# A change to a kernel

A Trainium2 kernel in Tile. Each change is traced through the code before it is run; then its result is given, and at the end why.

## The inputs

From the reference program:

~~~python
D_MODEL = 1024
BATCH = 1
SEQ = 512
DEPTH = 1
LN_EPS = 1e-5
RMS_EPS = 1e-6
GLA_HEADS = 4
GLA_DK = D_MODEL // 2
GLA_DV = D_MODEL
GLA_HK = GLA_DK // GLA_HEADS
GLA_HV = GLA_DV // GLA_HEADS
GLA_GATE_RANK = 16
GLA_TAU = 16.0
GLA_CHUNK = 64
MLA_HEADS = 8
MLA_Q_RANK = 384
MLA_KV_RANK = 256
MLA_NOPE = 128
MLA_ROPE = 64
MLA_V = 128
MLA_QK = MLA_NOPE + MLA_ROPE
ROPE_THETA = 10000.0
Q_BLOCK = 128
D_FF = 4 * D_MODEL
N_BRANCH = 2
DEEPNORM_ALPHA = (2.0 * DEPTH) ** 0.25
DEEPNORM_BETA = (8.0 * DEPTH) ** -0.25
IN_SPLITS = (GLA_DK, GLA_DK, GLA_DV, GLA_DV, GLA_GATE_RANK, MLA_Q_RANK, MLA_KV_RANK + MLA_ROPE, N_BRANCH * D_MODEL)
D_IN = sum(IN_SPLITS)
kernel_name = 'hybrid_gla_mla_deepnorm_block'
~~~

The reference program's inputs, by name, type and shape:

~~~text
x: float32 [1, 512, 1024]
positions: int32 [1, 512]
ln_in_g: float32 [1024]
ln_in_b: float32 [1024]
w_in: float32 [1, 1024, 5840]
w_gla_a2: float32 [1, 16, 512]
b_gla_a2: float32 [1, 512]
gla_norm_g: float32 [1, 1024]
w_o_gla: float32 [1, 1024, 1024]
q_a_norm_g: float32 [1, 384]
w_q_b: float32 [1, 384, 1536]
kv_a_norm_g: float32 [1, 256]
w_kv_b: float32 [1, 256, 2048]
w_o_mla: float32 [1, 1024, 1024]
b_gate: float32 [1, 2048]
w_out: float32 [1, 1024, 1024]
ln1_g: float32 [1, 1024]
ln1_b: float32 [1, 1024]
w_ff1: float32 [1, 1024, 4096]
w_ff2: float32 [1, 4096, 1024]
ln2_g: float32 [1, 1024]
ln2_b: float32 [1, 1024]
~~~

## The kernel

This version passes the check below. Parts that the changes do not touch are left out, as marked.

~~~python
import math
from contextlib import ExitStack
import numpy as np
import concourse.bass as bass
import concourse.tile as tile
from concourse import mybir
from concourse._compat import with_exitstack
F32 = mybir.dt.float32
F32R = mybir.dt.float32r
BF = mybir.dt.bfloat16
I32 = mybir.dt.int32
U8 = mybir.dt.uint8
# ... lines 13 to 15 left out
P = 128
T = 512
D = 1024
NT = T // P
NK = D // P
# ... lines 21 to 23 left out
HV = 256
# ... lines 25 to 27 left out
NOPE = 128
ROPE = 64
HQ = NOPE + ROPE
DFF = 4 * D
ALPHA = 2.0 ** 0.25
C_Q, C_K, C_V, C_R, C_A, C_G = 0, 512, 1024, 2048, 3072, 3792
LAT = 720
LQ = 16
# ... lines 36 to 46 left out
def tile_hybrid_block(ctx: ExitStack, tc: tile.TileContext, I, out, dbg=None):
    nc = tc.nc
    dbg = dbg or {}
    consts = ctx.enter_context(tc.tile_pool(name="consts", bufs=1))
    pa = ctx.enter_context(tc.tile_pool(name="pa", bufs=32))
    pb = ctx.enter_context(tc.tile_pool(name="pb", bufs=22))
    sm = ctx.enter_context(tc.tile_pool(name="sm", bufs=4))
    pm = ctx.enter_context(tc.tile_pool(name="pm", bufs=4, space=bass.MemoryType.PSUM))
    px = ctx.enter_context(tc.tile_pool(name="px", bufs=4, space=bass.MemoryType.PSUM))
    pd = ctx.enter_context(tc.tile_pool(name="pd", bufs=1, space=bass.MemoryType.DRAM))
    uid = [0]
    def nm(s):
        uid[0] += 1
        return f"{s}_{uid[0]}"
    TAG_C = ('h0', 'qn', 'PT1', 'res', 'bc', 'T1', 'T2')
    TAG_W = {'wraw': 3, 'whi': 2, 'wlo': 2}
    def A(shape, dt=F32, n="a"):
        tag, bufs = ("C", 8) if n in TAG_C else (n, TAG_W[n]) if n in TAG_W else ("A", 24)
        return pa.tile(shape, dt, tag=tag, bufs=bufs, name=nm(n))
    def B(shape, dt=F32, n="b"):
# ... lines 67 to 72 stand in the diff
        return px.tile(list(shape), dt, tag="px", name=nm(n))
    def f(ap):
        return ap.bitcast(F32)
    act = nc.scalar.activation
    vtt = nc.vector.tensor_tensor
    vts = nc.vector.tensor_scalar
    stt = nc.vector.scalar_tensor_tensor
    gtt = nc.gpsimd.tensor_tensor
    mm = nc.tensor.matmul
    def bcast_row(name):
        t = A([P, D], F32, "bc")
        src = I[name]
        nc.scalar.dma_start(t, bass.AP(tensor=src.tensor, offset=src.offset, ap=[[0, P], [1, D]]))
        return t
    def split(src, hi, lo, scale=None):
        if scale is None:
            act(hi, src, AF.Copy)
            return vtt(lo, src, f(hi), op=ALU.subtract)
        else:
            act(hi, src, AF.Copy, scale=scale)
            return stt(lo, src, scale, f(hi), op0=ALU.mult, op1=ALU.subtract)
    ca = consts.tile([P, PACK_A], F32, name="ca")
    nc.scalar.dma_start(ca, I["c_pack_a"])
    xt = []
    def load_x(*tts):
        for tt in tts:
# ... lines 99 to 103 left out
    ident = ca[:, 0:P]
    g_in = ca[:, P:P + NK]
    b_in = ca[:, P + NK:P + 2 * NK]
# ... lines 107 to 111 left out
    stream = []
    st = {"dma": 0, "spl": 0, "gates": ()}
    DMA_AHEAD, SPLIT_AHEAD = 2, 1
    def plan(name, c0, n, k_lo=0, k_hi=None, heads=None, res=False, per=2):
        w = I[name]
        K = w.shape[0] // P
        k_hi = K if k_hi is None else k_hi
        idx = []
        for k0 in range(k_lo, k_hi, per):
            nk = min(per, k_hi - k0)
            if heads is None:
                src = w.rearrange("(k p) n -> p k n", p=P)
                dmas = [(slice(0, nk), src[:, k0:k0 + nk, c0:c0 + n], None)]
            else:
                hw, h0, nh = heads
                src = w.rearrange("(k p) (h c) -> p k h c", p=P, c=hw)
                cw = n // nh
                dmas = [(kk, src[:, k0 + kk, h0:h0 + nh, c0:c0 + cw], cw) for kk in range(nk)]
            idx.append(len(stream))
            stream.append({"dmas": dmas, "nk": nk, "n": n, "res": res})
        return {"idx": idx, "nk": k_hi - k_lo, "per": per}
    def pump(i):
        while st["dma"] < min(len(stream), i + 1 + DMA_AHEAD):
            e = stream[st["dma"]]
            st["dma"] += 1
            if "src" in e:
                continue
            raw = A([P, e["nk"], T * 2 // e["nk"]], F32, "wraw")
            for sl, src, cw in e["dmas"]:
                dst = raw[:, sl, :e["n"]]
                if cw is not None:
                    dst = dst.rearrange("p (h c) -> p h c", c=cw)
                nc.sync.dma_start(dst, src)
            e["raw"] = raw
        while st["spl"] < min(len(stream), i + 2 + SPLIT_AHEAD):
            e = stream[st["spl"]]
            if st["spl"] > i + e.get("ahead", SPLIT_AHEAD) and not e["res"]:
                break
            nk, n = e["nk"], e["n"]
            hi, lo = [A([P, nk, T * 2 // nk], F32R, w) for w in HOME["a" if e["res"] else e.get("home", "w")]]
            raw = e["src"]() if "src" in e else e.pop("raw")
            with ExitStack() as gates:
                for g in st["gates"]:
                    gates.enter_context(tc.issue_after(g.ins))
                st["ins"] = act(hi[:, :nk, :n], raw[:, :nk, :n], AF.Copy)
                vtt(lo[:, :nk, :n], raw[:, :nk, :n], f(hi[:, :nk, :n]), op=ALU.subtract)
            st["gates"] = ()
            e["w"] = (hi, lo)
            st["spl"] += 1
    def weights(pl, k):
# ... lines 162 to 164 left out
        hi, lo = stream[i]["w"]
        return hi[:, k % per, :], lo[:, k % per, :]
    active = []
    def spawn(g):
        active.append(g)
        return g
# ... lines 171 to 176 left out
    def tick(width):
        for g in list(active[:width or WID[0]]):
            step(g)
    def finish(*gs):
        while any(g in active for g in gs):
            for g in list(active):
                if g in gs:
                    step(g)
    def part(x, i, c):
        return x[i][:, c] if isinstance(x, tuple) else x[:, i, c]
    def gemm_fm(pl, xs, n, evac, width=None, toks=slice(0, T), accs=None, guard=None):
        na = n // P
        accs = accs or [MM() for _ in range(na)]
        for k in range(pl["nk"]):
            hi, lo = weights(pl, k)
            xh, xl = part(xs[k], 0, toks), part(xs[k], 1, toks)
            first, last = k == 0, k == pl["nk"] - 1
            for a in range(na):
                c = slice(a * P, (a + 1) * P)
                o = accs[a][:, toks]
                mm(o, hi[:, c], xh, start=first, stop=False)
                mm(o, hi[:, c], xl, start=False, stop=False)
                mm(o, lo[:, c], xh, start=False, stop=last)
            if not last:
                tick(width)
        if guard:
            guard()
        if evac is not None:
            for a in range(na):
                evac(a, accs[a])
                if a == na // 2 - 1:
                    pump(pl["idx"][-1] + 1)
        tick(width)
        return accs
    def gemm_tm(pls, xs, n, evac, width=None, tts=range(NT), guard=None, ks=None, accs=None, new=None, fine=False):
        accs = {} if accs is None else accs
        share = n <= 256 and len(pls) == 1 and len(tts) == NT
        nk = pls[0]["nk"]
        for k in ks or range(nk):
            ws = [weights(pl, k) for pl in pls]
            first, last = k == 0, k == nk - 1
            for tt in tts:
                c = slice(tt * P, (tt + 1) * P)
                xh, xl = xs[k][:, 0, c], xs[k][:, 1, c]
                for j, (hi, lo) in enumerate(ws):
                    if first:
                        if share and tt % 2:
                            accs[tt, j] = accs[tt - 1, j][:, 256:]
                        else:
                            accs[tt, j] = (new or MM)()
                    o = accs[tt, j][:, :n]
                    opens = first and not (share and tt % 2)
                    mm(o, xh, hi[:, :n], start=opens, stop=False, skip_group_check=share)
                    mm(o, xh, lo[:, :n], start=False, stop=False, skip_group_check=share)
                    mm(o, xl, hi[:, :n], start=False, stop=last, skip_group_check=share)
                if fine:
                    tick(width)
            if not last and not fine:
                tick(width)
        if evac is None:
            return accs
        if guard:
            guard()
        todo = [(tt, j) for tt in tts for j in range(len(pls))]
        for i, (tt, j) in enumerate(todo):
            evac(tt, j, accs[tt, j])
# ... lines 243 to 249 stand in the diff
    for i in range(2):
# ... lines 251 to 272 stand in the diff
        PL["kn", pr] = plan("w_kv_b", 0, 2 * P, heads=(2 * P, 2 * pr, 2))
        PL["mv", pr] = plan("w_kv_b", P, 2 * P, heads=(2 * P, 2 * pr, 2))
    PL["yg", 0] = plan("w_o_gla", 0, T)
    plan_pair(0)
    PL["yg", 1] = plan("w_o_gla", T, T)
    plan_pair(1)
    plan_pair(2)
    plan_pair(3)
    for mb in range(2):
        PL["ym", mb] = plan("w_o_mla", mb * T, T)
    def plan_zip(key, specs):
        pls = [{"idx": [], "nk": 8, "per": 2} for _ in specs]
        for k0 in range(0, 8, 2):
            for j, (name, c0, kb, res) in enumerate(specs):
                pls[j]["idx"] += plan(name, c0, T, kb + k0, kb + k0 + 2, res=res)["idx"]
        PL[key] = pls
# ... lines 289 to 294 left out
    for ci in range(FC):
# ... lines 296 to 298 left out
        if ci < FC - 1:
            plan_src(("f2", ci), [(op, hf) for op, hf, _ in WIN], HOMES)
# ... lines 301 to 303 left out
    def ln_rows(src, dst, mv, on_act=False):
        bst = S([P, 2, 6], F32, "bst")
        for j in range(2):
            nc.vector.bn_stats(bst[:, j, :], src[:, j * T:(j + 1) * T])
        nc.vector.bn_aggr(mv, bst)
        vts(mv[:, 1:2], mv[:, 1:2], LN_EPS, None, op0=ALU.add)
        gtt(mv[:, 1:2], mv[:, 1:2], mhalf[:, 0:1], op=ALU.pow)
        if on_act:
            nmr = S([P, 1], F32, "nmr")
            stt(nmr, mv[:, 0:1], -1.0, mv[:, 1:2], op0=ALU.mult, op1=ALU.mult)
# ... lines 314 to 320 stand in the diff
                outs.append(A([P, 2, T], F32R, n) if n == "h0" else (B([P, T], F32R, n), B([P, T], F32R, n)))
# ... lines 322 to 333 stand in the diff
                act(tmp, p[:, :256], AF.Identity, scale=g[:, k:k + 1], bias=b[:, k:k + 1])
            else:
                vts(tmp, p[:, :256], g[:, k:k + 1], b[:, k:k + 1], op0=ALU.mult, op1=ALU.add)
            hd = vtt(lo, tmp, f(hi), op=ALU.subtract)
            if n == "h1":
# ... lines 339 to 349 stand in the diff
    act(identb, ident, AF.Copy)
    cb = consts.tile([P, PACK_B], F32, name="cb")
    nc.scalar.dma_start(cb, I["c_pack_b"])
    cut = np.cumsum([0, 3, 2, NK, GH, 2 * NK, NK, NK, P, 32]).tolist()
    qag, kvg, glg, bga, bgt, ln1g, ln1b, neg, invf = [cb[:, cut[i]:cut[i + 1]] for i in range(9)]
    posi = consts.tile([P, NT], I32, name="posi")
    nc.scalar.dma_start(posi, I["positions"].rearrange("(t p) -> p t", p=P))
    lmask = consts.tile([P, len(LEVELS), 64], U8, name="lmask")
    lmi = B([P, len(LEVELS), 64], I32, "lmi")
    nc.scalar.dma_start(lmi, I["c_lmask"])
    wa2 = B([80, T], F32, "wa2")
# ... lines 361 to 374 stand in the diff
        ang = B([P, NT, 32], F32, "ang")
        for tt in range(NT):
            vts(ang[:, tt, :], invf, posf[:, tt:tt + 1], None, op0=ALU.mult)
        yield
        angs = []
        for sh in (0.0, 0.25):
            kq = B([P, NT, 32], F32, "kq")
            vts(kq, ang, 1.0 / (2.0 * math.pi), sh, op0=ALU.mult, op1=ALU.add)
            vts(kq, kq, MAGIC, None, op0=ALU.add)
            vts(kq, kq, MAGIC, None, op0=ALU.subtract)
            r = B([P, NT, 32], F32, "rr")
            stt(r, kq, -TWO_PI_1, ang, op0=ALU.mult, op1=ALU.add)
            stt(r, kq, -TWO_PI_2, r, op0=ALU.mult, op1=ALU.add)
            stt(r, kq, -TWO_PI_3, r, op0=ALU.mult, op1=ALU.add)
            vts(r, r, sh * 2.0 * math.pi, PI_F, op0=ALU.add, op1=ALU.min)
            vts(r, r, -PI_F, None, op0=ALU.max)
            angs.append(r)
            yield
        act(sn2[:, :, 32:], angs[0], AF.Sin)
        act(cs2[:, :, :32], angs[1], AF.Sin)
        nc.vector.tensor_copy(cs2[:, :, 32:], cs2[:, :, :32])
        vts(sn2[:, :, :32], sn2[:, :, 32:], -1.0, None, op0=ALU.mult)
        yield
    def rope(src, cs, sn, dst, tmp, tmp2):
        vtt(tmp, src, cs, op=ALU.mult)
# ... lines 400 to 406 stand in the diff
                lat[a] = A([P, LAT], F32, "lat")
            if (a + i) % 2 == 0:
# ... lines 409 to 417 stand in the diff
        QK[a] = A([P, 2, T], F32, "qk")
        act(QK[a][:, 1, :], ps, AF.Copy, scale=P ** -0.5)
    def ev_k(a, ps):
        nc.vector.tensor_copy(QK[a][:, 0, :], ps)
    qlT, ckT, GL, KKs = [], [], [], []
    aT = B([80, T], F32R, "aT")
    wa = B([80, T], F32R, "wa")
    def rms_T(c0, n, g, outs):
        ss = S([P, NT], F32, "ss")
        for tt in range(NT):
            j = B([P, T], F32, "sqj")
            with tc.issue_after(st["ins"].ins):
                act(j[:, :n], lat[tt][:, c0:c0 + n], AF.Square, accum_out=ss[:, tt:tt + 1])
        vts(ss, ss, 1.0 / n, RMS_EPS, op0=ALU.mult, op1=ALU.add)
        rs = S([P, NT], F32, "rs")
        gtt(rs, ss, mhalf[:, :NT], op=ALU.pow)
        yield
        for tt in range(NT):
            vts(lat[tt][:, c0:c0 + n], lat[tt][:, c0:c0 + n], rs[:, tt:tt + 1], None, op0=ALU.mult)
        yield
        for k in range(n // P):
            p = PX()
            for tt in range(NT):
                nc.tensor.transpose(p[:, tt * P:(tt + 1) * P], lat[tt][:, c0 + k * P:c0 + (k + 1) * P], ident)
# ... lines 442 to 448 stand in the diff
        for tt in range(NT):
            nc.tensor.transpose(p[:16, tt * P:(tt + 1) * P], lat[tt][:, 0:16], ident)
        act(wa, wa2, AF.Copy)
        vtt(wa[64:80], wa2[64:80], f(wa[64:80]), op=ALU.subtract)
        act(aT, wa2, AF.Copy, scale=0.0)
        yield
        for i in (0, 2):
            act(aT[32 * i:32 * i + 16], p[:16, :], AF.Copy)
        at = B([16, T], F32, "at")
        vtt(at, p[:16, :], f(aT[0:16]), op=ALU.subtract)
# ... lines 459 to 461 left out
        for h in range(GH):
# ... lines 463 to 467 left out
            vts(g, z, bga[:, h:h + 1], 0.0, op0=ALU.add, op1=ALU.min)
            azs.append(az)
            GL.append(g)
            if h % 2 == 1:
                yield
        with tc.issue_after(last.ins):
            for h in range(GH):
                last = act(azs[h], azs[h], AF.Exp, scale=-1.0)
        yield
        with tc.issue_after(last.ins):
            for h in range(GH):
                last = act(azs[h], azs[h], AF.Ln, bias=1.0)
        t_ln[0] = last
        for h in range(GH):
# ... lines 482 to 491 stand in the diff
        kt1 = B([P, NT, ROPE], F32, "kt1")
        kt2 = B([P, NT, ROPE], F32, "kt2")
        for tt in range(NT):
            rope(lat[tt][:, LKR:LKR + ROPE], cs2[:, tt, :], sn2[:, tt, :], kr[:, tt, :], kt1[:, tt, :], kt2[:, tt, :])
        yield
        krh = B([P, NT, 2, ROPE], F32R, "krh")
        krl = B([P, NT, 2, ROPE], F32R, "krl")
        nc.gpsimd.memset(f(krl[:, :, 1, :]), 0.0)
        for i in range(2):
            act(krh[:, :, i, :], kr, AF.Copy)
        vtt(krl[:, :, 0, :], kr, f(krh[:, :, 0, :]), op=ALU.subtract)
        yield
        KK = A([P, 2, T], F32R, "KK")
        p = PX(dt=F32R)
        for tt in range(NT):
            nc.tensor.transpose(p[:, tt * P:(tt + 1) * P], krh[:, tt].rearrange("p a b -> p (a b)"), identr)
        act(KK[:, 0, :], f(p), AF.Copy)
        p = PX(dt=F32R)
        for tt in range(NT):
            nc.tensor.transpose(p[:, tt * P:(tt + 1) * P], krl[:, tt].rearrange("p a b -> p (a b)"), identr)
        yield
        act(KK[:, 1, :], f(p), AF.Copy)
        KKs.append(KK)
    def lr(t2, s):
        v = t2[:, 0, :]
        return bass.AP(tensor=v.tensor, offset=v.offset, ap=[v.ap[0], [2 * s, T // (2 * s)], [T + s, 2], [1, s]])
    def pairs(v, s):
        return v.rearrange("p (n two s) -> p n two s", two=2, s=s)
# ... lines 520 to 624 stand in the diff
    def gla_levels(h):
        qk = QK[h]
        QK[h] = None
        rp = A([P, 2, T], F32, "rp")
        nc.vector.tensor_copy(rp[:, 1, :], GL[h])
        nc.gpsimd.memset(rp[:, 0, :], 0.0)
        SD = B([P, NT, P], F32, "SD")
        SDf = SD.rearrange("p t i -> p (t i)")
        s128 = s256 = None
        def advance(s):
            Rv, Pv = pairs(rp[:, 0, :], s), pairs(rp[:, 1, :], s)
            n = T // (2 * s)
            gtt(Rv[:, :, 0, :], Rv[:, :, 0, :], Pv[:, :, 1, s - 1:s].to_broadcast([P, n, s]), op=ALU.add)
            gtt(Pv[:, :, 1, :], Pv[:, :, 1, :], Pv[:, :, 0, s - 1:s].to_broadcast([P, n, s]), op=ALU.add)
# ... lines 639 to 664 left out
        for i in range(2):
            t2 = slice(2 * i * P, 2 * (i + 1) * P)
# ... lines 667 to 715 left out
    def gla_out(h):
# ... lines 717 to 725 left out
        vh, vl = Vh[h]
        ss = S([P, NT], F32, "gss")
        ps = []
# ... lines 729 to 741 left out
        rs = S([P, NT], F32, "grs")
# ... lines 743 to 761 left out
    scale = HQ ** -0.5
    def mla_qr(g):
        qst = []
        def ev_qr(a, j, ps):
            src = ps[:, :4 * ROPE].rearrange("p (h c) -> p h c", c=ROPE)
            csb = cs2[:, a, None, :].to_broadcast([P, 4, ROPE])
            snb = sn2[:, a, None, :].to_broadcast([P, 4, ROPE])
            t1 = B([P, 4, ROPE], F32, "rt1")
            t2 = B([P, 4, ROPE], F32, "rt2")
            rope(src, csb, snb, t1, t1, t2)
            q2 = B([P, 4, 2, ROPE], F32R, "q2")
            split(t1, q2[:, :, 0, :], q2[:, :, 1, :], scale=scale)
            qst.append(q2)
        gemm_tm([PL["qr", g]], qlT, 4 * ROPE, ev_qr)
        def tr():
            for h in range(4):
                p = PX(dt=F32R)
                for tt in range(NT):
                    nc.tensor.transpose(p[:, tt * P:(tt + 1) * P], qst[tt][:, h].rearrange("p a b -> p (a b)"), identr)
                yield
                q = B([P, T], F32R, "QS")
                act(q, f(p), AF.Copy)
                QS[4 * g + h] = q
        return spawn(tr())
    def mla_pair(pr):
        vt = [None] * NT
# ... lines 788 to 794 left out
            def e(a, ps):
                dst[a] = A([P, 2, T], F32R, "qn")
                split(ps, dst[a][:, 0, :], dst[a][:, 1, :], scale=sc)
# ... lines 798 to 800 left out
        return ([spawn(mla_head(2 * pr + a, a, qn[a], kn[a], vt)) for a in range(2)],
                lambda guard=None: gemm_tm([PL["mv", pr]], ckT, 256, ev_v, guard=guard))
    def mla_head(h, hl, qn, kn, vt):
        for _ in range((0 if h == MH - 1 else STAG) * hl):
# ... lines 805 to 845 left out
        for j in range(NT):
            c = slice(hl * P, (hl + 1) * P)
            vh, vl = vt[j][:, 0, c], vt[j][:, 1, c]
            if j == 0:
                ph, pl, od = PT0[:, 0, :], PT0[:, 1, :], o
            elif j == 1:
                ph, pl, od = PT1[:, 0, :384], PT1[:, 1, :384], o[:, 128:]
            elif j == 2:
                ph, pl, od = PT2[:, 0, :], PT2[:, 1, :], o[:, 256:]
            else:
                ph, pl, od = PT1[:, 0, 384:], PT1[:, 1, 384:], o[:, 384:]
            mm(od, vh, ph, start=j == 0, stop=False)
            mm(od, vh, pl, start=False, stop=False)
            mm(od, vl, ph, start=False, stop=j == NT - 1)
        yield
        om = A([P, 2, T], F32R, "omT")
        st["om"] = split(o, om[:, 0, :], om[:, 1, :])
        omT[h] = om
    def ln_in1():
        for i in range(4):
            if i == 0:
                load_x(2)
            if i == 2:
                load_x(3)
            yield
        with tc.issue_after(last_in.ins):
# ... lines 872 to 878 stand in the diff
        if hf == 1:
            finish(t_ln1)
            t_prep = spawn(prep())
# ... lines 882 to 892 stand in the diff
            yield from gla_levels(h)
            lv[h] = True
    def lane_out():
        for h in range(GH):
            yield from gla_out(h)
    t_lv, t_out = spawn(lane_levels()), spawn(lane_out())
    def levels_upto(h):
# ... lines 900 to 938 stand in the diff
                tick(2)
            return omT[h]
    omT_lazy = Lazy()
    finish(*t_gla)
    WID[0] = 2
    y_gla(0)
    WID[0] = 4
    t0, mv = mla_pair(0)
    mv()
    y_gla(1)
    t1, mv = mla_pair(1)
    mv(lambda: finish(*t0))
    t2, mv = mla_pair(2)
# ... lines 952 to 958 stand in the diff
            t = A([P, D], F32, "res")
            nc.sync.dma_start(t, I["x"][tt * P:(tt + 1) * P, :])
            res.append(t)
            yield
        bg, bb = bcast_row("ln_in_g"), bcast_row("ln_in_b")
        yield
        act(bg, bg, AF.Copy, scale=ALPHA)
        act(bb, bb, AF.Copy, scale=ALPHA)
        yield
        while len(mT) < NK:
            yield
        for tt in range(NT):
            t = res[tt]
            with tc.issue_after(st["om"].ins):
                stt(t, t, mvin[:, tt, 0:1], bg, op0=ALU.subtract, op1=ALU.mult)
                stt(t, t, mvin[:, tt, 1:2], bb, op0=ALU.mult, op1=ALU.add)
            yield
    def ev_res(a, j, ps):
        vtt(res[a][:, j * T:(j + 1) * T], ps, res[a][:, j * T:(j + 1) * T], op=ALU.add)
    acc01 = {}
# ... lines 979 to 985 stand in the diff
            mv = S([P, 2], F32, "mv")
            ln_rows(res[tt], res[tt], mv)
        yield
        for k, _ in enumerate(ln_transpose(res, ln1g, ln1b, h1T, hf, n="h1")):
            if k % 2:
                yield
    gemm_tm(PL["out"], mT, T, ev_res, tts=(0, 1), ks=range(4, NK), accs=acc01)
    finish(t_res)
    t_ln = spawn(ln1(0))
    gemm_tm(PL["out"], mT, T, ev_res, tts=(2, 3), fine=True)
    finish(t_ln)
    st["gates"] = st["ln"]
    t_ln = spawn(ln1(1))
    accs = gemm_fm(PL["f1", 0, 0], h1T, T, None, toks=slice(0, 256))
# ... lines 1000 to 1008 left out
        for tt in range(NT):
# ... lines 1010 to 1013 left out
    def ln2(tt, bst=None):
# ... lines 1015 to 1037 left out
    def win_sums(ci):
# ... lines 1039 to 1043 left out
        for hf in range(2):
            q12 = WQ.pop((("f2", ci), ("12", hf)))
            t1 = WQ[("f2", ci), ("T1", hf)] = A([P, 2, T], F32, "T1")
# ... lines 1047 to 1051 left out
            t2 = WQ[("f2", ci), ("T2", hf)] = A([P, 2, T], F32, "T2")
            held(t2, q12, WQ[("f2", ci), ("11", hf)], op=ALU.add)
            yield
    def win_hid(R, ops):
        a11, a12, a21, a22 = R[:, 0, :256], R[:, 1, :256], R[:, 0, 256:], R[:, 1, 256:]
        X = A([P, 4, 256], F32, "hx")
# ... lines 1058 to 1063 left out
        xh, xl = A([P, 4, 256], F32R, "xh"), A([P, 4, 256], F32R, "xl")
# ... lines 1065 to 1068 left out
        ops[2], ops[3], ops[5], ops[6] = [(xh[:, i], xl[:, i]) for i in range(4)]
        ops[4] = (t[:, 0], t[:, 1])
        yield
    def win_f2(ci, hid):
        bank = {}
        for n, (op, hf, ph) in enumerate(WIN):
            i = PL["f2", ci][n]
            pump(i)
            hi, lo = stream[i]["w"]
            for pp in range(2):
                for t in range(2):
                    key = ({3: 0, 6: 0, 5: 2}.get(ph, ph), t)
                    opens = key not in bank
# ... lines 1082 to 1086 left out
                    xh, xl = hid[2 * hf + pp][ph]
                    mm(o, xh[:, c], hi[:, pp], start=opens, stop=False, skip_group_check=True)
                    mm(o, xh[:, c], lo[:, pp], start=False, stop=False, skip_group_check=True)
                    mm(o, xl[:, c], hi[:, pp], start=False, stop=hf == 1 and pp == 1, skip_group_check=True)
                tick(4)
            if n in (5, 6):
                t2, q21 = WT.pop((ci, n - 5))
                vtt(t2, t2, q21, op=ALU.subtract)
                WQ[("f2", ci), ("T4", n - 5)] = t2
            if hf == 1:
                for t in range(2):
                    o = bank[{3: 0, 6: 0, 5: 2}.get(ph, ph), t]
                    e = B([P, T], F32, "ev")
                    st["ev"] = act(e, o, AF.Copy, scale=-1.0 if ph == 4 else 1.0)
                    for tt, j in (((0, 0),), ((0, 0),), ((2, 1),), ((0, 1),), ((2, 0),), ((0, 1),), ((2, 0), (2, 1)))[ph]:
# ... lines 1102 to 1108 stand in the diff
        win = ci < FC - 1
        if ci == 0:
            win_load(0)
        def ev_h(a, ps):
            r = B([P, T], F32, "relu")
            act(r, ps, AF.Relu)
            if win:
                if a % 2 == 0:
                    hid.append({"R": A([P, 2, T], F32, "hr")})
                ops = hid[-1]
                R = ops["R"]
# ... lines 1120 to 1146 left out
        else:
# ... lines 1148 to 1154 left out
            for c0, n in ((0, T), (T, 256), (T + 256, 256)):
                acc = MM()[:, :n]
                ws = slice(c0 % T, c0 % T + n)
                for k in range(nb):
                    hi, lo = weights(PL["f2last"][c0 // T], k)
                    xh, xl = hid[k][:, 0, tt * P:], hid[k][:, 1, tt * P:]
# ... lines 1161 to 1206 left out
~~~

## The check

Each version is built for the chip and then run in the instruction-level simulator with its race detector on. The run must end, and the outputs must be finite and agree with the reference within bounds. A version can fail by a data race, a semaphore race, a deadlock, NaN or inf, wrong values, a read of memory that it has not written, or a refusal by the build. The simulator fills memory that was never written with NaN and refuses most reads of bytes that still belong to an earlier tile. Tile gives a tile its slot at its first write; tiles of one tag take their slots in the order in which the code first writes them, while other ready work may be reordered; a deadlock over slots is found when the kernel is built.

## Change 1, to the kernel above

~~~diff
--- before.py
+++ after.py
@@ -67,6 +67,9 @@
         return pb.tile(shape, dt, tag="B", name=nm(n))
     def S(shape, dt=F32, n="s"):
         return sm.tile(shape, dt, tag=n, name=nm(n))
+    def DR(shape, n):
+        n = nm(n)
+        return pd.tile(shape, F32, tag=n, name=n)
     def MM(n="mm"):
         return pm.tile([P, T], F32, tag="mm", name=nm(n))
     def PX(shape=(P, T), dt=F32, n="px"):
@@ -243,7 +246,7 @@
             if i == len(todo) // 2 - 1:
                 pump(pls[-1]["idx"][-1] + 1)
         tick(width)
-    VHOMES = "wwrawwrawwrawwra"[:14]
+    THOMES = ("wwrwwrwwrwwrww", "rwwrwwrwwrwwrw")
     HOMES = "wwrawarawawawa"
     half = LAT // 2
     PL = {}
@@ -251,22 +254,23 @@
         PL["lat", i] = plan("w_in", C_A + i * half, half, res=True)
     PL["q"] = plan("w_in", C_Q, T)
     PL["k"] = plan("w_in", C_K, T)
+    for hp in range(2):
+        PL["v", hp] = plan("w_in", C_V + hp * T, T)
+        PL["r", hp] = plan("w_in", C_R + hp * T, T)
+    def plan_qr(g):
+        PL["qr", g] = plan("w_q_b", NOPE, 4 * ROPE, heads=(HQ, 4 * g, 4))
     WQ = {}
     HOME = {"w": ("whi", "wlo"), "r": ("wraw", "wraw"), "a": ("xh", "xl")}
-    VR = (("11", 0), ("21", 1), ("t1", 2), ("t2", 3), ("22", 5), ("t3", 6), ("t4", 4))
+    TM = (("11", 0), ("21", 1), ("t1", 2), ("t2", 3), ("t3", 6), ("22", 5), ("t4", 4))
     def plan_src(key, seq, homes):
         PL[key] = []
         for n, op in enumerate(seq):
             PL[key].append(len(stream))
             stream.append({"src": lambda q=(key, op): WQ[q], "nk": 2, "n": T, "res": False, "ahead": 2,
                            "home": homes[n]})
-    for hp in range(2):
-        plan_src(("vr", hp), [(op, hf) for op, _ in VR for hf in range(2)], VHOMES)
-    def plan_qr(g):
-        PL["qr", g] = plan("w_q_b", NOPE, 4 * ROPE, heads=(HQ, 4 * g, 4))
     for br in range(2):
-        for mb in range(2):
-            PL["g", br, mb] = plan("w_in", C_G + br * D + mb * T, T)
+        plan_src(("g", br), [(op, hf) for op, _ in TM for hf in range(2)], THOMES[br])
+    for br in range(2):
         plan_qr(br)
     def plan_pair(pr):
         PL["qn", pr] = plan("w_q_b", 0, 2 * P, heads=(HQ, 2 * pr, 2))
@@ -314,7 +318,7 @@
             act(dst, src, AF.Identity, scale=mv[:, 1:2], bias=nmr)
         else:
             vts(dst, src, mv[:, 0:1], mv[:, 1:2], op0=ALU.subtract, op1=ALU.mult)
-    def ln_transpose(rows, g, b, outs, hf, alt=False, n="h0", raws=None):
+    def ln_transpose(rows, g, b, outs, hf, alt=False, n="h0"):
         tk = slice(hf * 256, (hf + 1) * 256)
         for k in range(NK):
             if len(outs) <= k:
@@ -322,12 +326,7 @@
             p = MM() if alt and k in (4, 5) else PX()
             for i in range(2):
                 nc.tensor.transpose(p[:, i * P:(i + 1) * P], rows[2 * hf + i][:, k * P:(k + 1) * P], ident)
-            if raws is None:
-                tmp = B([P, 256], F32, "lnt")
-            else:
-                if k % 2 == 0:
-                    raws.append(B([P, 2, 256], F32, "hraw"))
-                tmp = raws[-1][:, k % 2]
+            tmp = B([P, 256], F32, "lnt")
             hi, lo = part(outs[k], 0, tk), part(outs[k], 1, tk)
             ha = act(hi, p[:, :256], AF.Identity, scale=g[:, k:k + 1], bias=b[:, k:k + 1])
             if alt and k % 2:
@@ -339,11 +338,11 @@
                 st["ln"] = (ha, hd)
             yield hd
     mvin = consts.tile([P, NT, 2], F32, name="mvin")
-    hT, hraw = [], ([], [])
+    hT = []
     def ln_in0():
         for tt in range(2):
             ln_rows(xt[tt], xt[tt], mvin[:, tt, :], on_act=tt == 0)
-        yield from ln_transpose(xt, g_in, b_in, hT, 0, alt=True, raws=hraw[0])
+        yield from ln_transpose(xt, g_in, b_in, hT, 0, alt=True)
     pump(-1)
     last_in = list(ln_in0())[3]
     act(identr, ident, AF.Copy)
@@ -361,14 +360,18 @@
     nc.gpsimd.memset(wa2, 0.0)
     for i in range(3):
         nc.scalar.dma_start(wa2[32 * i:32 * i + 16, :], I["w_gla_a2"])
-    hbg = consts.tile([P, 2 * NK], F32, name="hbg")
+    bgd = DR([2 * NK, P], "bgd")
     cs2 = consts.tile([P, NT, ROPE], F32, name="cs2")
     sn2 = consts.tile([P, NT, ROPE], F32, name="sn2")
     def prep():
         with tc.issue_after(last_in.ins):
-            vts(hbg, bgt, 0.5, None, op0=ALU.mult)
             nc.vector.tensor_copy(negb, neg)
             nc.vector.tensor_copy(lmask, lmi)
+        p = PX()
+        nc.tensor.transpose(p[:2 * NK, :P], bgt, ident)
+        bt = B([2 * NK, P], F32, "bt")
+        nc.vector.tensor_copy(bt, p[:2 * NK, :P])
+        nc.scalar.dma_start(bgd, bt)
         posf = consts.tile([P, NT], F32, name="posf")
         with tc.issue_after(last_in.ins):
             nc.vector.tensor_copy(posf, posi)
@@ -400,7 +403,7 @@
         vtt(tmp2[..., 0:32], src[..., 32:64], sn[..., 0:32], op=ALU.mult)
         vtt(tmp2[..., 32:64], src[..., 0:32], sn[..., 32:64], op=ALU.mult)
         gtt(dst, tmp, tmp2, op=ALU.add)
-    lat, latd = [None] * NT, [None] * NT
+    lat = [None] * NT
     def ev_lat(i):
         def e(a, j, ps):
             if lat[a] is None:
@@ -409,9 +412,6 @@
                 nc.vector.tensor_copy(lat[a][:, i * half:(i + 1) * half], ps[:, :half])
             else:
                 act(lat[a][:, i * half:(i + 1) * half], ps[:, :half], AF.Copy)
-            if i == 1:
-                latd[a] = pd.tile([P, LAT - LQ], F32, tag=nm("latd"), name=nm("latd"))
-                nc.sync.dma_start(latd[a], lat[a][:, LQ:])
         return e
     QK = [None] * GH
     def ev_q(a, ps):
@@ -442,7 +442,9 @@
             yield
             o = A([P, 2, T], F32R, "latT")
             split(p, o[:, 0, :], o[:, 1, :], scale=g[:, k:k + 1])
-            outs.append(o)
+            d = DR([P, 2, T], "latd")
+            nc.sync.dma_start(d, f(o))
+            outs.append(d)
     t_ln = [None]
     def latents():
         p = PX()
@@ -482,10 +484,6 @@
             gtt(GL[h], GL[h], azs[h], op=ALU.subtract)
         yield
     def latents2():
-        for tt in range(NT):
-            lat[tt] = A([P, LAT], F32, "lat")
-            nc.sync.dma_start(lat[tt][:, LQ:], latd[tt])
-        yield
         yield from rms_T(LQ, QR, qag, qlT)
         yield from rms_T(LKV, KVR, kvg, ckT)
         kr = B([P, NT, ROPE], F32, "kr")
@@ -520,105 +518,25 @@
     Vh = [None] * GH
     Rg = [None] * GH
     ogT = [None] * NK
-    hops, NB = [], 3
-    def h_sums():
-        for p in range(4):
-            (a11, a12), (a21, a22) = [(hraw[i][p][:, 0], hraw[i][p][:, 1]) for i in range(2)]
-            X = A([P, 4, 256], F32, "hx")
-            vtt(X[:, 0], a21, a22, op=ALU.subtract)
-            vtt(X[:, 1], X[:, 0], a11, op=ALU.subtract)
-            yield
-            vtt(X[:, 2], a12, X[:, 1], op=ALU.add)
-            vtt(X[:, 3], a11, a21, op=ALU.subtract)
-            yield
-            ops = {0: hT[2 * p][:, :, :256], 1: hT[2 * p + 1][:, :, :256], 4: hT[2 * p + 1][:, :, 256:]}
-            ops = {ph: (x[:, 0], x[:, 1]) for ph, x in ops.items()}
-            if p >= NB:
-                ah, al = A([P, 4, 256], F32R, "sh"), A([P, 4, 256], F32R, "sl")
-            for i in range(2):
-                c = slice(2 * i, 2 * i + 2)
-                xh, xl = (ah[:, c], al[:, c]) if p >= NB else (B([P, 2, 256], F32R, "sh"), B([P, 2, 256], F32R, "sl"))
-                split(X[:, c], xh, xl)
-                ops[(2, 5)[i]], ops[(3, 6)[i]] = (xh[:, 0], xl[:, 0]), (xh[:, 1], xl[:, 1])
-                yield
-            hops.append(ops)
-    def vr_load(hp, *ops):
-        w = I["w_in"].rearrange("(k p) n -> p k n", p=P)
-        for op in ops:
-            for hf in range(2):
-                src = [w[:, 4 * hf + i:4 * hf + i + 3:2, (C_V, C_R)[j] + hp * T:(C_V, C_R)[j] + (hp + 1) * T]
-                       for i, j in {"11": ((0, 0),), "21": ((1, 0),), "22": ((1, 1),), "t1": ((0, 1), (0, 0)),
-                                    "t3": ((0, 1), (1, 1))}[op]]
-                t = WQ[("vr", hp), (op, hf)] = A([P, 2, T], F32, "wq")
-                nc.sync.dma_start(t, src[0])
-                if len(src) == 2:
-                    nc.gpsimd.dma_start(t, src[1], accum_op=ALU.add)
-    def vr_sum(hp, a, b, to):
-        for hf in range(2):
-            t = WQ[("vr", hp), (to, hf)] = WQ[("vr", hp), (a, hf)]
-            vtt(t, t, WQ[("vr", hp), (b, hf)], op=ALU.add)
-    def proj_vr(hp, width=None):
+    def proj_v(hp, guard=None):
         hs = (2 * hp, 2 * hp + 1)
-        bank, e5, u2, vs, rs = {}, {}, {}, {}, {}
-        def v_out(a, x):
+        def e(a, j, ps):
             for i, h in enumerate(hs):
-                if h not in vs:
-                    vs[h] = (A([P, NT, HV], F32R, "vh"), A([P, NT, HV], F32R, "vl"))
-                split(x[:, i * HV:(i + 1) * HV], vs[h][0][:, a, :], vs[h][1][:, a, :])
-        def r_out(a, x, y):
-            t, th = B([P, T], F32, "vt"), B([P, T], F32, "th")
-            vtt(t, x, y, op=ALU.subtract)
-            act(th, t, AF.Tanh, scale=0.5)
+                if Vh[h] is None:
+                    Vh[h] = (A([P, NT, HV], F32R, "vh"), A([P, NT, HV], F32R, "vl"))
+                split(ps[:, i * HV:(i + 1) * HV], Vh[h][0][:, a, :], Vh[h][1][:, a, :])
+        gemm_tm([PL["v", hp]], hT, T, e, guard=guard)
+    def proj_r(hp):
+        hs = (2 * hp, 2 * hp + 1)
+        def e(a, j, ps):
+            th = B([P, T], F32, "th")
+            act(th, ps, AF.Tanh, scale=0.5)
             for i, h in enumerate(hs):
-                if h not in rs:
-                    rs[h] = A([P, NT, HV], F32, "rg")
-                c = slice(i * HV, (i + 1) * HV)
-                stt(rs[h][:, a, :], th[:, c], 1.0, t[:, c], op0=ALU.add, op1=ALU.mult)
-        for n, (op, ph) in enumerate(VR):
-            i = PL["vr", hp][2 * n]
-            pump(i + 1)
-            if op == "21":
-                vr_sum(hp, "t1", "22", "t2")
-            elif op == "t1":
-                vr_sum(hp, "t2", "21", "t4")
-            for t in range(2):
-                key = ("a" if ph in (0, 3, 6, 4) else "b", t)
-                opens = ph in (0, 2)
-                if opens:
-                    bank[key] = MM()
-                o, c = bank[key], slice(t * P, (t + 1) * P)
-                for hf in range(2):
-                    hi, lo = stream[i + hf]["w"]
-                    for pp in range(2):
-                        xh, xl = hops[2 * hf + pp][ph]
-                        mm(o, xh[:, c], hi[:, pp], start=opens, stop=False, skip_group_check=True)
-                        opens = False
-                        mm(o, xh[:, c], lo[:, pp], start=False, stop=False, skip_group_check=True)
-                        mm(o, xl[:, c], hi[:, pp], start=False, stop=hf == 1 and pp == 1, skip_group_check=True)
-                    tick(width)
-                if ph == 0:
-                    bank["b", t] = MM()
-                    act(bank["b", t], o, AF.Copy)
-                elif ph == 1:
-                    v_out(t, o)
-                elif ph == 2:
-                    e5[t] = B([P, T], F32, "e5")
-                    act(e5[t], o, AF.Copy)
-                elif ph == 3:
-                    u2[t] = B([P, T], F32, "u2")
-                    act(u2[t], o, AF.Copy)
-                elif ph == 5:
-                    r_out(t, o, u2[t])
-                elif ph == 6:
-                    r_out(2 + t, e5[t], o)
-                elif ph == 4:
-                    v_out(2 + t, o)
-            if op == "11":
-                vr_load(hp, "t3")
-            if hp == 0 and op in ("t2", "22", "t3"):
-                vr_load(1, *{"t2": ("11",), "22": ("t1",), "t3": ("21", "22")}[op])
-        for h in hs:
-            Vh[h], Rg[h] = vs[h], rs[h]
+                if Rg[h] is None:
+                    Rg[h] = A([P, NT, HV], F32, "rg")
+                stt(Rg[h][:, a, :], th[:, i * HV:(i + 1) * HV], 1.0, ps[:, i * HV:(i + 1) * HV],
+                    op0=ALU.add, op1=ALU.mult)
+        gemm_tm([PL["r", hp]], hT, T, e)
     SS = [None] * GH
     def rows(s):
         return P - s if s >= 32 else P
@@ -872,7 +790,7 @@
             for tt in (2, 3):
                 ln_rows(xt[tt], xt[tt], mvin[:, tt, :])
         yield
-        yield from ln_transpose(xt, g_in, b_in, hT, 1, alt=False, raws=hraw[1])
+        yield from ln_transpose(xt, g_in, b_in, hT, 1, alt=False)
     t_ln1 = spawn(ln_in1())
     t_prep = None
     for hf in range(2):
@@ -882,11 +800,10 @@
         for i in range(2):
             gemm_tm([PL["lat", i]], hT, half, ev_lat(i), tts=(2 * hf, 2 * hf + 1))
     t_lat = spawn(latents())
-    t_hs = spawn(h_sums())
     gemm_fm(PL["q"], hT, T, ev_q)
-    vr_load(0, "11", "t1", "21", "22")
+    t_lat2 = spawn(latents2())
     gemm_fm(PL["k"], hT, T, ev_k)
-    finish(t_prep, t_lat, t_hs)
+    finish(t_prep, t_lat)
     lv = [False] * GH
     def lane_levels():
         for h in range(GH):
@@ -900,39 +817,165 @@
         while not lv[h]:
             step(t_lv)
     WID[0] = 3
-    proj_vr(0)
-    levels_upto(1)
-    proj_vr(1)
+    proj_v(0)
+    proj_r(0)
+    finish(t_lat2)
+    proj_v(1, lambda: levels_upto(1))
+    def tm_load(key, w, c0, *what):
+        w = w.rearrange("(k p) n -> p k n", p=P)
+        for op in what:
+            i, j = int(op[0]) - 1, int(op[1]) - 1
+            for hf in range(2):
+                t = WQ[key, (op, hf)] = A([P, 2, T], F32, "wq")
+                nc.sync.dma_start(t, w[:, 4 * hf + i:4 * hf + i + 3:2, c0 + j * T:c0 + (j + 1) * T])
+    def gate_load(br, *what):
+        tm_load(("g", br), I["w_in"], C_G + br * D, *what)
+    gate_load(0, "11", "12", "21", "22")
+    proj_r(1)
     t_gla = [t_lv, t_out]
-    t_lat2 = spawn(latents2())
-    gt = [None] * NK
-    for br in range(2):
-        for mb in range(2):
-            def ev_g(a, ps):
-                m = mb * 4 + a
-                if gt[m] is None:
-                    gt[m] = A([P, 2, T], F32, "gt")
-                act(gt[m][:, br, :], ps, AF.Tanh, scale=0.5, bias=hbg[:, br * NK + m:br * NK + m + 1])
-            gemm_fm(PL["g", br, mb], hT, T, ev_g)
+    hops = []
+    def h_sums():
+        for p in range(4):
+            raw = A([P, 2, T], F32, "hraw")
+            for i in range(2):
+                h = hT[2 * p + i]
+                vtt(raw[:, i], f(h[:, 0]), f(h[:, 1]), op=ALU.add)
+            a11, a12, a21, a22 = raw[:, 0, :256], raw[:, 1, :256], raw[:, 0, 256:], raw[:, 1, 256:]
+            yield
+            X = A([P, 4, 256], F32, "hx")
+            vtt(X[:, 0], a21, a22, op=ALU.subtract)
+            vtt(X[:, 1], X[:, 0], a11, op=ALU.subtract)
+            yield
+            vtt(X[:, 2], a12, X[:, 1], op=ALU.add)
+            vtt(X[:, 3], a11, a21, op=ALU.subtract)
+            yield
+            ops = {0: hT[2 * p][:, :, :256], 1: hT[2 * p + 1][:, :, :256], 4: hT[2 * p + 1][:, :, 256:]}
+            ops = {ph: (x[:, 0], x[:, 1]) for ph, x in ops.items()}
+            for i in range(2):
+                xh, xl = B([P, 2, 256], F32R, "sh"), B([P, 2, 256], F32R, "sl")
+                split(X[:, 2 * i:2 * i + 2], xh, xl)
+                ops[(2, 5)[i]], ops[(3, 6)[i]] = (xh[:, 0], xl[:, 0]), (xh[:, 1], xl[:, 1])
+                yield
+            hops.append(ops)
+    def tm_sum(key, a, b, to, new=False):
+        for hf in range(2):
+            s = WQ[key, (a, hf)]
+            t = WQ[key, (to, hf)] = A([P, 2, T], F32, "wq") if new else s
+            vtt(t, s, WQ[key, (b, hf)], op=ALU.add)
+    def gemm_win(key, ops, evac, bias, after=None):
+        bank, e5, u2 = {}, {}, {}
+        for n, (op, ph) in enumerate(TM):
+            i = PL[key][2 * n]
+            pump(i + 1)
+            if op == "21":
+                tm_sum(key, "t1", "22", "t2")
+                tm_sum(key, "12", "22", "t3")
+            elif op == "t1":
+                tm_sum(key, "t2", "21", "t4")
+            for t in range(2):
+                bk = ("a" if ph in (0, 3, 6, 4) else "b", t)
+                if ph in (0, 2):
+                    bank[bk] = MM()
+                    act(bank[bk], bias[:, int(ph == 2)], AF.Copy)
+                o, c = bank[bk], slice(t * P, (t + 1) * P)
+                for hf in range(2):
+                    hi, lo = stream[i + hf]["w"]
+                    for pp in range(2):
+                        while len(ops) <= 2 * hf + pp:
+                            tick(3)
+                        xh, xl = ops[2 * hf + pp][ph]
+                        mm(o, xh[:, c], hi[:, pp], start=False, stop=False, skip_group_check=True)
+                        mm(o, xh[:, c], lo[:, pp], start=False, stop=False, skip_group_check=True)
+                        mm(o, xl[:, c], hi[:, pp], start=False, stop=hf == 1 and pp == 1, skip_group_check=True)
+                    tick(3)
+                if ph == 0:
+                    bank["b", t] = MM()
+                    act(bank["b", t], o, AF.Copy)
+                elif ph == 1:
+                    evac(t, 0, o, None)
+                elif ph == 2:
+                    e5[t] = B([P, T], F32, "e5")
+                    act(e5[t], o, AF.Copy)
+                elif ph == 3:
+                    u2[t] = B([P, T], F32, "u2")
+                    act(u2[t], o, AF.Copy)
+                elif ph == 5:
+                    evac(t, 1, o, u2[t])
+                elif ph == 6:
+                    evac(2 + t, 1, o, e5[t])
+                elif ph == 4:
+                    evac(2 + t, 0, o, None)
+            if after:
+                after(op)
+    gt = [[None] * NT for _ in range(2)]
+    brow = {}
+    def load_brow(br):
+        t = A([P, 2, T], F32, "brow")
+        src = bgd[8 * br:8 * br + 8, :]
+        nc.scalar.dma_start(t.rearrange("p a b -> p (a b)"),
+                            bass.AP(tensor=src.tensor, offset=src.offset, ap=[[0, P], [1, D]]))
+        vtt(t[:, 1], t[:, 0], t[:, 1], op=ALU.add)
+        brow[br] = t
+    def gates(br):
+        def ev_g(tt, j, ps, e):
+            if gt[br][tt] is None:
+                gt[br][tt] = A([P, D], F32, "gt")
+            g = gt[br][tt][:, j * T:(j + 1) * T]
+            if e is None:
+                act(g, ps, AF.Tanh, scale=0.5)
+            else:
+                vtt(g, *((e, ps) if tt > 1 else (ps, e)), op=ALU.subtract)
+                act(g, g, AF.Tanh, scale=0.5)
+        def after(op):
+            if br == 0 and op in LOADS:
+                gate_load(1, *LOADS[op])
+            if br == 0 and op == "22":
+                tm_sum(("g", 1), "12", "11", "t1", new=True)
+        gemm_win(("g", br), hops, ev_g, brow[br], after)
         if br == 0:
-            finish(t_lat2)
-        mla_qr(br)
+            for tt in range(NT):
+                gtd.append(DR([P, D], "gtd"))
+                nc.sync.dma_start(gtd[tt], gt[0][tt])
+    LOADS = {"21": ("11",), "t2": ("12",), "t3": ("22",), "22": ("21",)}
+    gtd = []
+    spawn(h_sums())
+    load_brow(0)
+    tm_sum(("g", 0), "12", "11", "t1", new=True)
+    gates(0)
+    load_brow(1)
+    gates(1)
     hT = None
+    for outs in (qlT, ckT):
+        for k, d in enumerate(outs):
+            outs[k] = A([P, 2, T], F32R, "latT")
+            nc.sync.dma_start(f(outs[k]), d)
+    for tt in range(NT):
+        gt[0][tt] = A([P, D], F32, "gt")
+        nc.sync.dma_start(gt[0][tt], gtd[tt])
+    for g in range(2):
+        mla_qr(g)
     def y_gla(mb):
-        def ev_y(a, ps):
-            g = gt[mb * 4 + a]
-            stt(g[:, 0, :], g[:, 0, :], 1.0, ps, op0=ALU.add, op1=ALU.mult)
-        gemm_fm(PL["yg", mb], ogT, T, ev_y)
+        def ev_y(a, j, ps):
+            g = gt[0][a][:, mb * T:(mb + 1) * T]
+            stt(g, g, 1.0, ps, op0=ALU.add, op1=ALU.mult)
+        gemm_tm([PL["yg", mb]], ogT, T, ev_y)
     mT = []
+    def m_T(mb):
+        for k in range(4 * mb, 4 * mb + 4):
+            p = (MM if mb else PX)()
+            for tt in range(NT):
+                nc.tensor.transpose(p[:, tt * P:(tt + 1) * P], gt[0][tt][:, k * P:(k + 1) * P], ident)
+            yield
+            m = A([P, 2, T], F32R, "mT")
+            st["om"] = split(p, m[:, 0, :], m[:, 1, :], scale=0.5)
+            mT.append(m)
     def y_mla(mb, guard=None):
-        def ev_y2(a, ps):
-            g = gt[mb * 4 + a]
-            stt(g[:, 1, :], g[:, 1, :], 1.0, ps, op0=ALU.add, op1=ALU.mult)
-            vtt(g[:, 0, :], g[:, 0, :], g[:, 1, :], op=ALU.add)
-            m = A([P, 2, T], F32R, "mT")
-            st["om"] = split(g[:, 0, :], m[:, 0, :], m[:, 1, :], scale=0.5)
-            mT.append(m)
-        gemm_fm(PL["ym", mb], omT_lazy, T, ev_y2, guard=guard)
+        def ev_y2(a, j, ps):
+            g, h = [gt[br][a][:, mb * T:(mb + 1) * T] for br in range(2)]
+            stt(h, h, 1.0, ps, op0=ALU.add, op1=ALU.mult)
+            vtt(g, g, h, op=ALU.add)
+        gemm_tm([PL["ym", mb]], omT_lazy, T, ev_y2, guard=guard)
+        return spawn(m_T(mb))
     class Lazy:
         def __getitem__(self, h):
             while omT[h] is None:
@@ -952,7 +995,7 @@
     mv(lambda: finish(*t1))
     t3, mv = mla_pair(3)
     mv(lambda: finish(*t2))
-    y_mla(0)
+    t_m = y_mla(0)
     res = []
     def residual():
         for tt in range(NT):
@@ -979,7 +1022,8 @@
     t_res = spawn(residual())
     def out_early():
         gemm_tm(PL["out"], mT, T, None, tts=(0, 1), ks=range(4), accs=acc01, new=PX)
-    y_mla(1, out_early)
+    t_m1 = y_mla(1, lambda: (finish(t_m), out_early()))
+    finish(t_m1)
     h1T = []
     def ln1(hf):
         for tt in (2 * hf, 2 * hf + 1):
@@ -1102,7 +1146,7 @@
                         nc.gpsimd.dma_start(res[tt + t][:, j * T:(j + 1) * T], e, accum_op=ALU.add)
             if n == 9 and ci + 1 < FC - 1:
                 win_load(ci + 1)
-    WQ, WT = {}, {}
+    WT = {}
     for ci in range(FC):
         nb = 8
         hid = []
~~~

### Trace

1. Hunks in order. `DR` adds uniquely tagged DRAM tiles in `pd`. `THOMES`, `TM` and the plans: V and R become plain `plan` streams, the gates become `plan_src` streams, and qr is planned after both gates. `ln_transpose` loses `raws`; its `tmp` is B. `prep` transposes `bgt` through PX to B tile `bt`, then to DRAM `bgd`; `hbg` goes. `ev_lat` no longer spills `lat`; `rms_T` spills latT to DRAM instead. `proj_vr` is replaced by `proj_v` and `proj_r`. `y_gla`, `y_mla` become token-major, with `m_T` transposing. `WQ` is no longer rebound.

2. Does the stream order match consumption? Planned: lat, q, k, v0, r0, v1, r1, g0, g1, qr0, qr1. Calls: `proj_v(0)`, `proj_r(0)`, `proj_v(1)`, `proj_r(1)`, `gates(0)`, `gates(1)`, `mla_qr(0)`, `mla_qr(1)`. They agree.

3. Is any `WQ` key read before it exists? A source entry is split when `spl <= i + 2`. r1 has four entries; its third reaches g0 "11" hf0. `gate_load(0, ...)` stands before `proj_r(1)`, and v1's last pump reaches only r1. At g0 "t4" the pump takes g1 "11", loaded after "21". At g1 "11" it takes "21", loaded after g0 "22". At g1 "21" it takes "t1", summed after g0 "22" from "12" (loaded after "t2") and "11". g1 "22" was loaded after "t3". Every key is set.

4. Do the in-place sums destroy an unsplit operand? At "21", `pump(i + 1)` splits through i+3, both halves of t1; only then does `tm_sum(key, "t1", "22", "t2")` overwrite it. "12" becomes t3 after t1 was formed in new tiles. At "t1", t2 is split before t4 overwrites it, and 21 was split one phase earlier. "22" is never overwritten. Order in the code closes this.

5. Algebra. Phases: P0=a11·w11, P1=a12·w21, P2=(a21−a22)(w11+w12), P3=(a21−a22−a11)(w11+w12+w22), P6=(a11−a21)(w12+w22), P5=(a12+a21−a22−a11)w22, P4=a22·(sum of all four). Bank b in phase 1 holds P0+P1, which is C11. P2+P5−(P0+P3) gives a11w12+a12w22. P2−(P0+P3+P6) gives a21w12+a22w22. P0+P3+P6+P4 gives a21w11+a22w21. Taking phase 6 before 5 touches bank a before bank b, so neither result moves.

6. Bias: bank a starts at b0, the second bank b at b0+b1. C11 and C21 carry b0; `o − u2` leaves b1; `e5 − o` leaves b1. `(e, ps) if tt > 1 else (ps, e)` selects the right sign. Tanh takes scale 0.5 of the full bias, equal to the old halved bias. `bgd` rows 8br..8br+7 read flat give feature m·128+p, as `bgt` columns did.

7. Seeding: every matmul has `start=False`, after `act(bank[bk], bias..., AF.Copy)`. The Trainium skill's PSUM page says engine writes leave the written bits alone, so the seed survives only where the bits are set. `proj_r(1)` opens four MM accumulators at n=512, all live together in four banks; each opening matmul clears and then sets all 512 columns on four quadrants. Window users after that write whole columns without clearing. Lanes could take MM in lines left out; those cannot be judged. On the printed lines the bits are set.

8. MM slots in a window: a0, b0, a1, b1 in phase 0; b0 and b1 are evacuated in phase 1 before phase 2 takes new ones. At most four are live.

9. Weight homes: window `wwrw` needs three whi slots against 2. Is that a cycle? Entry 3 waits for entry 0's matmuls; those need entries 0 and 1, `hops` and banks, nothing from entry 3. The split is late, not stuck. For t4, entries 12 and 13 wait on the matmuls of entries 9 and 10, which need no gate tile.

10. Tag B, 22 slots: `hops` now hold 4×4=16 for both gates. e5 and u2 add 4, giving 20. Remaining GL, SD and lane temporaries must share the rest until the lanes end. By then `levels_upto(1)` has run, r1 gives eight more ticks, and `while len(ops) <= 2 * hf + pp: tick(3)` steps all three generators through about 20 `h_sums` steps. Lines 639 to 761 are partly out, so the lane count is not formed; no cycle appears in print.

11. Tag A, 24 slots: around phase 6 with the lanes done, KK 1, ogT 8, gt 2, wq 10 (t3, 22, t4, g1 11, g1 12) make 21, and two new gt make 23. This is tight but fits, and wq tiles leave on being split. An unfinished head would add its `vh`, `vl` and `rg`, and its tiles in the unseen lines. Later: KK 1, ogT 8, gt 8, latT 5 make 22, the same as with the former gt layout.

12. DRAM spills: latT is written by `nc.sync.dma_start(d, f(o))` and read back through `f(outs[k])`; gtd likewise. The DMA page says same-queue DMAs are unordered, so a semaphore is needed; Tile tracks the tile accesses and emits it. `bgd` is read through a hand-built AP whose `tensor` is the tile's, as in `lr`, so the dependency is on the same tensor. All copies are float32 to float32, legal on HWDGE.

13. `latents2` reads `cs2`, `sn2`. `prep` was spawned earlier and has few steps, while `latents2` passes two `rms_T` generators before `rope`; `finish(t_prep, t_lat)` then closes it. `lat` is never rebound, so its bytes are those scaled in place per column range.

14. `Vh[h]` and `Rg[h]` become non-None at their first evacuation. No tick runs inside the evac loop (only `pump`), so a lane never sees them half written. Whether `gla_out` waits on `Rg` stands in left-out lines; it is not guessed.

15. `y_mla(0)` fills columns 0 to 511 of gt; `m_T(0)` transposes k=0..3 of exactly those. The guard runs `finish(t_m)` before `out_early` reads mT[0..3]. `out_early` then holds four PX; `m_T(1)` uses MM, after the evacuation, so no slot cycle. `split(..., scale=0.5)` takes one PSUM input. `ogT` is indexed `[:, 0, c]`; its creation is left out.

16. Weighing: no printed line yields a fault. Remaining risk is a slot cycle in A or B, then an unseen lane wait. The riskiest new access is the matmul accumulating onto the ScalarE-seeded bias; `gemm_tm([PL["r", hp]], hT, T, e)`, which sets all columns of four banks, closes it. The forecast is a pass.

Verdict before the run: it passes the check (chance of passing: 69 in 100).

### Result

The version passed the check.

## Why change 1 passed

A near version deadlocked:

~~~text
DeadlockException: Deadlock detected!
Tile wraw_1063_5126 (needed by I-5127, InstDMACopy from kernel.py::147) is waiting for a slot of tag 'wraw' of pool 'pa' (bufs=3); all of that tag's slots are held by wraw_1054_5080, wraw_1057_5086, wraw_1060_5120.
Tile px_1046_5048 (needed by I-5049, InstMatmult from kernel.py::967) is waiting for a slot of tag 'px' of pool 'px' (bufs=4); all of that tag's slots are held by px_1036_4976, px_1037_4980, px_1038_4984, px_1039_4988.
If the tiles on a line above must be live at the same time, raise bufs= for their tag or give some of them another tag.
  line 1247, in kernel: with _tile.TileContext(nc, schedule_with_timeline_sim=True) as tc:
~~~

From that version to this one:

~~~diff
--- before.py
+++ after.py
@@ -963,5 +963,5 @@
     def m_T(mb):
         for k in range(4 * mb, 4 * mb + 4):
-            p = PX()
+            p = (MM if mb else PX)()
             for tt in range(NT):
                 nc.tensor.transpose(p[:, tt * P:(tt + 1) * P], gt[0][tt][:, k * P:(k + 1) * P], ident)
~~~

The tightest place is the eight PSUM slots around `y_mla(1)`. Its four accumulators hold tag "mm" while the guard runs `finish(t_m)` and then `out_early`. That call opens `acc01` with `new=PX`: two token tiles by two column halves, so all four "px" slots. Those sums end only in `gemm_tm(PL["out"], mT, T, ev_res, tts=(0, 1), ks=range(4, NK), accs=acc01)`, which needs `mT[4]` to `mT[7]`, and `m_T(1)` makes these.

`p = (MM if mb else PX)()` keeps it right. By the time `m_T(1)` writes, `ev_y2` has drained the "mm" accumulators. `m_T(0)` may use PX because `finish(t_m)` ends it before `out_early`.

The near version had `p = PX()`. Its message shows the transpose I-5049 waiting for px_1046_5048, with px_1036 to px_1039 holding every slot. They are likely the four `acc01` tiles, since the message does not name their writers. The wraw line is likely the weight stream stalled behind the same cycle.

The rule comes from the message and the code: a tile needs a free slot of its tag at first write, so the producer of an open sum's operands cannot need a slot that the sum holds.

The trace in hindsight. Step 15 decided it: "`out_early` then holds four PX; `m_T(1)` uses MM, after the evacuation, so no slot cycle". The near version's run confirms exactly that.

Step 4 has one slip: "21 was split one phase earlier". At "t1", entries 2 and 3 had already been split by the end of `pump(i + 1)` in phase "11", at least two phases earlier. The conclusion stands, since `tm_sum(key, "t2", "21", "t4")` only reads 21.

Step 11 overcounts the wq tiles at phase 6. `pump(i + 1)` in phase "t2" already splits t3, and the matmuls of phase 6 need those splits, so t3 is not live together with the two new gt. At that point the error is on the safe side.

Steps 7, 10, 11 and 14 leaned on left-out lines (lane use of MM, B and A, and the wait on `Rg`). For this schedule the build settles those slot doubts, and the simulator pass settles the values from the seeded banks. It settles nothing about the chip.

To carry over. When a change lets a partial sum stay open in PSUM across other work, check that whatever produces its remaining operands takes its first-written tiles from a tag with slots that the open sum does not hold.
